# A change to a kernel

A Trainium2 kernel in Tile. Each change is traced through the code before it is run; then its result is given, and at the end why.

## The inputs

From the reference program:

~~~python
D_MODEL = 1024
BATCH = 1
SEQ = 1024
DEPTH = 2
CTX_LEN = 256
GRID_W = 64
N_EVEN = (DEPTH + 1) // 2
N_ODD = DEPTH // 2
NORM_EPS = 1e-6
F32 = jnp.float32
LRU_WIDTH = D_MODEL
LRU_HEADS = 8
LRU_HEAD_DIM = LRU_WIDTH // LRU_HEADS
LRU_CONV = 4
LRU_C = 8.0
S5_WIDTH = D_MODEL // 2
S5_GROUP = 16
S5_GROUPS = S5_WIDTH // S5_GROUP
S5_STATE = 64
S5_DT_MIN = 1e-3
S5_DT_MAX = 1e-1
EVEN_SPLITS = (LRU_WIDTH, 2 * LRU_WIDTH, 2 * LRU_WIDTH + S5_WIDTH)
EVEN_IN = 2 * LRU_WIDTH + 2 * S5_WIDTH
EVEN_MIX = LRU_WIDTH + S5_WIDTH
MLA_HEADS = 8
MLA_Q_RANK = 384
MLA_KV_RANK = 256
MLA_NOPE = 128
MLA_ROPE = 64
MLA_V = 128
MLA_WIDTH = MLA_HEADS * MLA_V
MLA_SPLITS = (MLA_Q_RANK, MLA_Q_RANK + MLA_KV_RANK, MLA_Q_RANK + MLA_KV_RANK + MLA_ROPE)
MLA_IN = MLA_Q_RANK + MLA_KV_RANK + MLA_ROPE + MLA_WIDTH
MLA_SCALE = 1.0 / math.sqrt(MLA_NOPE + MLA_ROPE)
ROPE_AXIS = MLA_ROPE // 2
ROPE_BASE = 10000.0
Q_BLOCK = 128
kernel_name = 'hybrid_rglru_s5_mla_prefix_dit'
~~~

The reference program's inputs, by name, type and shape:

~~~text
x: float32 [1, 1024, 1024]
c: float32 [1, 1024]
ctx: float32 [1, 256, 1024]
c_ctx: float32 [1024]
norm_g: float32 [2, 1024]
mod_w: float32 [2, 1024, 3072]
mod_b: float32 [2, 3072]
ev_w_in: float32 [1, 1024, 3072]
lru_conv_w: float32 [1, 4, 1024]
lru_conv_b: float32 [1, 1024]
lru_wr: float32 [1, 2, 8, 128, 128]
lru_br: float32 [1, 2, 1024]
lru_wi: float32 [1, 2, 8, 128, 128]
lru_bi: float32 [1, 2, 1024]
lru_lam: float32 [1, 2, 1024]
s5_lam_re: float32 [1, 2, 32, 64]
s5_lam_im: float32 [1, 2, 32, 64]
s5_log_dt: float32 [1, 2, 32, 64]
s5_b_re: float32 [1, 2, 32, 64, 16]
s5_b_im: float32 [1, 2, 32, 64, 16]
s5_c_re: float32 [1, 2, 32, 16, 64]
s5_c_im: float32 [1, 2, 32, 16, 64]
s5_d: float32 [1, 32, 16]
s5_glu_w: float32 [1, 512, 512]
s5_glu_b: float32 [1, 512]
ev_w_out: float32 [1, 1536, 1024]
mla_w_in: float32 [1, 1024, 1728]
mla_q_norm: float32 [1, 384]
mla_w_uq: float32 [1, 384, 1536]
mla_kv_norm: float32 [1, 256]
mla_w_ukv: float32 [1, 256, 2048]
mla_w_out: float32 [1, 1024, 1024]
final_g: float32 [1024]
~~~

## The kernel

This version passes the check below. Parts that the changes do not touch are left out, as marked.

~~~python
import math
from contextlib import ExitStack
import numpy as np
import concourse.bass as bass
import concourse.tile as tile
from concourse import mybir
F32 = mybir.dt.float32
F32R = mybir.dt.float32r
AF = mybir.ActivationFunctionType
ALU = mybir.AluOpType
PSUM = bass.MemoryType.PSUM
DRAM = bass.MemoryType.DRAM
NCTX, NLAT, NT = 256, 1024, 1280
BLK = ((0, 256), (256, 512), (768, 512))
SEG = ((0, 256, 1), (256, 1024, 0))
CH, NCH = 8, 160
EXT = NCH + 32
MAGIC = 1.5 * 2.0 ** 23
TWO_PI = float(np.float32(6.283185))
ONE_PI = TWO_PI / 2
# ... lines 21 to 26 left out
def shape_constants():
# ... lines 28 to 35 left out
    kpow = np.stack([ang, mag], 1).astype(np.float32)
    c = np.arange(NCH)[None, :]
    tau = np.where(d == 0, c, np.where(c < 32, 31 - c, 191 - c)).astype(np.float32)
    dmask = np.zeros((4, 2, 16, 16), np.float32)
# ... lines 40 to 42 left out
    row = (t // 64).astype(np.float32)[:, None] * inv
# ... lines 44 to 50 left out
    return {
        "ident": ident, "sel": np.tile(np.eye(32, 2, dtype=np.float32), (4, 1)), "kpow": kpow, "tau": tau,
# ... lines 53 to 117 left out
class Kernel:
    def __init__(self, ctx, tc, t):
        self.tc, self.nc, self.t = tc, tc.nc, t
        self.const = ctx.enter_context(tc.tile_pool(name="const", bufs=1))
        self.dram = ctx.enter_context(tc.tile_pool(name="dram", bufs=1, space=DRAM))
# ... lines 123 to 126 left out
    def pool(self, name, side="left"):
        return self.tc.alloc_tile_pool(name=name, bufs=1, side=side, reuse_waits="tile")
    def tl(self, pool, shape, tag, bufs, dtype=F32):
        self.n += 1
        return pool.tile(shape, dtype, name=f"{tag}_{self.n}", tag=tag, bufs=bufs)
    def big(self, shape=(128, NT), dtype=F32, name="b"):
        self.n += 1
        return self.slots.tile(list(shape), dtype, name=f"{name}_{self.n}", tag="big", bufs=11)
    def far(self, shape=(128, NT), dtype=F32, name="f"):
        self.n += 1
        return self.rslots.tile(list(shape), dtype, name=f"{name}_{self.n}", tag="far", bufs=16)
# ... lines 138 to 141 left out
        return self.extra.tile(list(shape), dtype, name=f"{name}_{self.n}", tag="more", bufs=7)
    def bslot(self, shape=(128, NT), dtype=F32, name="s"):
        self.n += 1
        return self.bp.tile(list(shape), dtype, name=f"{name}_{self.n}", tag="b", bufs=8)
    def bank(self, shape, tag, bufs):
        n = math.prod(shape[1:])
        p = self.tl(self.ps, [128, 512], tag, bufs)[:, 0:n]
        if len(shape) == 2:
            return p
        names = "abc"[:len(shape) - 1]
        return p.rearrange(f"p ({' '.join(names)}) -> p {' '.join(names)}", **dict(zip(names, shape[1:])))
    def split(self, raw, pool, tag, bufs, shape):
        nc = self.nc
        self.n += 1
        hi = pool.tile(shape, F32R, name=f"{tag}_hi_{self.n}", tag=tag + "h", bufs=bufs)
        nc.scalar.copy(hi, raw)
        lo = pool.tile(shape, F32R, name=f"{tag}_lo_{self.n}", tag=tag + "l", bufs=bufs)
        nc.vector.tensor_sub(lo, raw, hi.bitcast(F32))
        return hi, lo
    def weights(self, src, k, n=128):
        return self.weight_parts(self.raw_weights(src, k, n))
    def raw_weights(self, src, k, n=128):
        self.n += 1
        raw = self.wp.tile([128, k, n], F32, name=f"wraw_{self.n}", tag="wraw", bufs=1)
        self.nc.sync.dma_start(raw, src)
        return raw
    def weight_parts(self, raw):
        return self.split(raw, self.wp, "w", 2, list(raw.shape))
# ... lines 170 to 173 left out
    def mm3(self, out, w, x, start, stop):
        mm = self.nc.tensor.matmul
        mm(out, w[0], x[0], start=start, stop=False)
        mm(out, w[0], x[1], start=False, stop=False)
        mm(out, w[1], x[0], start=False, stop=stop)
# ... lines 179 to 184 left out
    def load_const(self, *names):
        nc, t = self.nc, self.t
        for name in names:
            a = self.const.tile(list(t[name].shape), F32, name=f"c_{name}", tag=f"c_{name}")
            nc.sync.dma_start(a, t[name])
            setattr(self, name, a)
    def set_const(self):
        nc, c = self.nc, self.const
        self.ones = c.tile([128, 128], F32, name="ones")
        nc.vector.memset(self.ones, 1.0)
        self.ones_r = c.tile([128, 128], F32R, name="ones_r")
        nc.vector.tensor_copy(self.ones_r, self.ones)
        self.eps = c.tile([128, 1], F32, name="eps")
        nc.vector.memset(self.eps, EPS)
        self.anew = c.tile([128, EXT], F32, name="anew")
        nc.vector.memset(self.anew, 1.0)
        nc.vector.memset(self.anew[0:64, 0:1], 0.0)
        nc.vector.memset(self.anew[64:128, EXT - 1:EXT], 0.0)
        self.half_pi = c.tile([128, 1], F32, name="half_pi")
        nc.vector.memset(self.half_pi, math.pi / 2)
        self.cs = c.tile([128, 8, 32], F32, name="cs")
        nc.vector.memset(self.cs, 0.0)
        nc.scalar.activation(self.cs[:, :, 0:2], self.cT, AF.Silu)
        self.gneg = c.tile([128, 29], F32, name="gneg")
        nc.vector.tensor_scalar(self.gneg, self.gains[:, 0:29], -1.0, None, ALU.mult)
        self.mod = {}
        for layer, part in ((0, 0), (0, 1), (0, 2), (1, 0), (1, 1), (1, 2)):
            self.mod[layer, part] = c.tile([128, 2, 8], F32, name=f"mod{layer}{part}")
    def mod_load(self, runs, alloc):
        nc, t = self.nc, self.t
        tiles = []
        for j in range(4):
            m = alloc([128, 2, 512], name="mw")
            c0 = 0
            for layer, part, k0, nk in runs:
                a = part * 1024 + 128 * k0
                nc.sync.dma_start(m[:, :, c0:c0 + 128 * nk],
                                  t["mod_w"][layer, 256 * j:256 * j + 256, a:a + 128 * nk].rearrange("(a p) c -> p a c", a=2))
                c0 += 128 * nk
            tiles.append(m)
        return tiles
    def mod_unit(self, *a):
        for _ in self.mod_steps(*a):
            pass
    def mod_steps(self, runs, tiles, alloc, tag="s5", bufs=2):
        nc = self.nc
        pm = self.bank([128, 512], tag, bufs)
        for kt in range(8):
            g = 32 * (kt % 4)
            nc.tensor.matmul(pm[g:g + 32, :], self.cs[:, kt, :], tiles[kt // 2][:, kt % 2], start=(kt < 4), stop=(kt >= 4))
        row = alloc([128, 512], name="mrow")
        nc.vector.tensor_copy(row, pm)
        yield
        pt = self.bank([128, 4, 2], tag, bufs)
        for cc in range(4):
            nc.tensor.matmul(pt[:, cc], row[:, 128 * cc:128 * cc + 128], self.sel, start=True, stop=True)
        c0 = 0
        for layer, part, k0, nk in runs:
            for i in range(2):
                nc.vector.tensor_add(self.mod[layer, part][:, i, k0:k0 + nk], pt[:, c0:c0 + nk, i],
                                     self.mod_b[:, layer, part, k0:k0 + nk])
            c0 += nk
    def norm_scale(self, layer, k0, nk):
        sc = self.mod[layer, 1]
        g = self.gneg[:, 8 * layer + k0:8 * layer + k0 + nk]
        for i in range(2):
            self.nc.vector.scalar_tensor_tensor(sc[:, i, k0:k0 + nk], sc[:, i, k0:k0 + nk], 1.0, g, ALU.add, ALU.mult)
    def neg_rstd(self, banks, r, n):
        nc = self.nc
        for ps, s, z in banks:
            nc.scalar.activation(r[:, s:s + z], ps, AF.Ln, bias=self.eps, scale=1.0 / n)
        for ps, s, z in banks:
            e = r[:, s:s + z]
            t = self.row((128, z))
            nc.scalar.activation(e, e, AF.Exp, scale=-0.5)
            nc.scalar.activation(t, e, AF.Square, scale=math.sqrt(0.5 / n))
            nc.vector.scalar_tensor_tensor(t, ps, n * EPS, t, ALU.add, ALU.mult)
            nc.vector.scalar_tensor_tensor(e, t, -1.5, e, ALU.add, ALU.mult)
        return r
    def column_sums(self, acc, n=NT, tag="g", bufs=3):
        blocks = BLK if n == NT else [(s, min(512, n - s)) for s in range(0, n, 512)]
        banks = []
        for s, z in blocks:
            p = self.bank([128, z], tag, bufs)
            self.nc.tensor.matmul(p, self.ones, acc[:, s:s + z], start=True, stop=True)
            banks.append((p, s, z))
        return banks
    def token_rstd(self, accs, n, chans, tag="g", bufs=3):
        nc = self.nc
        nb = n // 128
        ps = self.bank([128, nb], tag, bufs)
        for j in range(nb):
            for i, acc in enumerate(accs):
                nc.tensor.matmul(ps[:, j:j + 1], acc[:, 128 * j:128 * j + 128], self.ones[:, 0:1],
                                 start=i == 0, stop=i == len(accs) - 1)
        return self.rstd_of(ps, chans), n
    def rstd_of(self, ps, chans):
        nc = self.nc
        nb = ps.shape[1]
        m = self.tl(self.const, [128, 3, 10], "rstd", 2)
        e, t, h = (m[:, i, 0:nb] for i in range(3))
        nc.scalar.activation(e, ps, AF.Sqrt, bias=self.eps, scale=1.0 / chans)
        nc.vector.tensor_scalar(h, ps, 0.5 / chans, 0.5 * EPS, ALU.mult, ALU.add)
        nc.vector.reciprocal(e, e)
        nc.vector.tensor_mul(t, e, e)
        nc.vector.tensor_mul(t, t, h)
        nc.vector.scalar_tensor_tensor(e, t, -1.5, e, ALU.add, ALU.mult)
        return e
    def spread(self, rstd, tag="g", bufs=3):
        e, n = rstd
        banks = []
        for s, z in BLK if n == NT else [(s, min(512, n - s)) for s in range(0, n, 512)]:
            p = self.bank([128, z], tag, bufs)
            for a in range(0, z, 128):
                j = (s + a) // 128
                self.nc.tensor.matmul(p[:, a:a + 128], e[:, j:j + 1].to_broadcast([128, 128]), self.ident, start=True, stop=True)
            banks.append((p, s, z))
        return banks
# ... lines 303 to 319 stand in the diff
        ts(n_, th, INV_2PI, MAGIC, ALU.mult, ALU.add)
        ts(n_, n_, -MAGIC, None, ALU.add)
        stt(u, n_, -C1, th, ALU.mult, ALU.add)
        stt(u, n_, -C2, u, ALU.mult, ALU.add)
        stt(u, n_, -C3, u, ALU.mult, ALU.add)
        ts(u, u, INV_2PI, None, ALU.mult)
# ... lines 326 to 352 stand in the diff
        nc.vector.reciprocal(den, den)
# ... lines 354 to 364 stand in the diff
        nc.vector.memset(bb[:, :, 32], 0.0)
        vx = lambda *shape: self.tl(sp, [128, *shape], "vx", 4)
        b_r, b_i = vx(32, 16), vx(32, 16)
        for k, b in enumerate((b_r, b_i)):
            nc.sync.dma_start(b, t["s5bc"][:, k])
        f_r, f_i = bc(fr, 16), bc(fi, 16)
        for k, (p, q, op) in enumerate(((b_r, b_i, ALU.subtract), (b_i, b_r, ALU.add))):
            y1, y2 = vx(32, 16), vx(32, 16)
            tt(y1, f_r, p, ALU.mult)
            tt(y2, f_i, q, ALU.mult)
            tt(bb[:, k, 0:32], y1, y2, op)
        return Pre, Pim, bb, ccp
    def s5_phases(self):
        nc = self.nc
        self.phdr = self.dram.tile([16, 128, 3, 2, NCH], F32, name="phdr")
        for q in range(4):
            v, n, m = (self.big([128, 8, NCH], name=a) for a in ("phase", "cosine", "negsin"))
            turn = self.s5_u8[:, 8 * q:8 * q + 8].unsqueeze(2).to_broadcast([128, 8, NCH])
            nc.vector.tensor_tensor(v, turn, self.tau.unsqueeze(1).to_broadcast([128, 8, NCH]), ALU.mult)
            nc.vector.tensor_scalar(n, v, MAGIC, -MAGIC, ALU.add, ALU.add)
            nc.vector.tensor_sub(v, v, n)
            yield
            nc.scalar.activation(n, v, AF.Abs)
            nc.scalar.activation(m, v, AF.Sin, scale=-TWO_PI)
            nc.scalar.activation(v, v, AF.Sin, scale=TWO_PI)
            nc.scalar.activation(n, n, AF.Sin, scale=-TWO_PI, bias=self.half_pi)
            for i, a in enumerate((n, v, m)):
                nc.gpsimd.dma_start(self.phdr[4 * q:4 * q + 4, :, i].rearrange("b p g c -> p b (g c)"),
                                  a.rearrange("p (b g) c -> p b (g c)", b=4))
            yield
    def s5_weights(self, Pre, Pim, bb, ccp):
        nc, sp = self.nc, self.sp
        tt, stt = nc.vector.tensor_tensor, nc.vector.scalar_tensor_tensor
        scr = self.s5scr = self.dram.tile([16, 128, 4, 2, 128], F32, name="s5scr")
        seq = self.s5seq = self.dram.tile([32, 16, 256], F32, name="s5seq")
        vx = lambda *shape: self.tl(sp, [128, *shape], "vx", 4)
        b4 = lambda a, m: a.unsqueeze(2).to_broadcast([128, 4, m, 16])
        p4 = lambda a: a.unsqueeze(3).to_broadcast([128, 4, a.shape[2], 16])
        for Q in range(8):
            gs = slice(4 * Q, 4 * Q + 4)
            if Q % 4 == 0:
                Kt = self.tl(sp, [128, 4, 144], "s5K", 1)
                pads = []
                for k in range(2):
                    p = self.tl(sp, [128, 16, 32], "pad", 2)
                    nc.gpsimd.memset(p, 0.0)
                    hg = slice(4 * Q, 4 * Q + 16)
                    nc.vector.tensor_copy(p[0:64, :, 0:16], bb[0:64, k, hg])
                    nc.vector.tensor_copy(p[64:128, :, 16:32], bb[64:128, k, hg])
                    pads.append(p)
            Vs = []
            for k in range(2):
                V, x = vx(4, 8, 16), vx(4, 8, 16)
                pr, pi = p4(Pre[:, gs, 0:8]), p4(Pim[:, gs, 0:8])
                tt(x, pi, b4(bb[:, 1 - k, gs], 8), ALU.mult)
                tt(V, pr, b4(bb[:, k, gs], 8), ALU.mult)
                Vs.append((V, x))
                yield
            for k, (V, x) in enumerate(Vs):
                tt(V, V, x, ALU.subtract if k == 0 else ALU.add)
                pt = self.bank([128, 4, 128], "s5", 2)
                for g in range(4):
                    nc.tensor.transpose(pt[:, g], V[:, g].rearrange("p j h -> p (j h)"), self.ident)
                st = self.tl(sp, [128, 4, 128], "st", 2)
                nc.scalar.copy(st, pt)
                self.stores.append((scr[2 * Q:2 * Q + 2, :, k].rearrange("b p g n -> p b g n"),
                                    st.rearrange("p (b g) n -> p b g n", b=2)))
                yield
            Cs = []
            for k in range(2):
                C, x = vx(4, 9, 16), vx(4, 9, 16)
                pr, pi = p4(Pre[:, gs, 8:17]), p4(Pim[:, gs, 8:17])
                tt(x, pi, b4(ccp[:, 1 - k, gs], 9), ALU.mult)
                tt(C, pr, b4(ccp[:, k, gs], 9), ALU.mult)
                Cs.append((C, x))
                yield
            for k, (C, x) in enumerate(Cs):
                if k == 0:
                    tt(C, C, x, ALU.subtract)
                else:
                    stt(C, C, -1.0, x, ALU.mult, ALU.subtract)
                for b in range(2):
                    self.stores.append((scr[2 * Q + b, :, 2 + k],
                                        C[:, 2 * b:2 * b + 2, 1:9].rearrange("p g m h -> p g (m h)")))
                yield
            Cs = [C for C, _ in Cs]
            pk = self.bank([128, 144], "s5", 2)
# ... lines 452 to 454 left out
                for k in range(2):
                    C = Cs[k][:, g4].rearrange("p m h -> p (m h)")
                    nc.tensor.matmul(o[:, 16:144], pads[k][:, g % 16], C[:, 16:144], start=(k == 0), stop=(k == 1))
                for k in range(2):
                    both = bb[:, k, g:g + 2].rearrange("p g h -> p (g h)")
                    nc.tensor.matmul(o[:, 0:16], both, Cs[k][:, g4, 0], start=(k == 0), stop=(k == 1))
            nc.scalar.copy(Kt[:, Q % 4], pk)
            stt(Kt[:, Q % 4, 0:16], self.dmask, self.s5d[:, Q:Q + 1], Kt[:, Q % 4, 0:16], ALU.mult, ALU.add)
            if Q % 4 == 3:
                dst = seq[4 * Q - 12:4 * Q + 4].rearrange("(q g) h n -> g h q n", g=4)
                for g4 in range(4):
                    a = 32 * g4
                    self.stores.append((dst[g4, :, :, 128:256], Kt[a:a + 16, :, 0:128]))
                    self.stores.append((dst[g4, :, :, 0:128], Kt[a + 16:a + 32, :, 16:144]))
            yield
    def start(self, outs):
        nc, t = self.nc, self.t
        mp = self.pool("mod0")
        mw = lambda shape, name: self.tl(mp, shape, name, 6)
        unit = lambda part, u: ((0, part, 4 * u, 4),)
        xt, xp, self.n0 = [], [], []
        def load_x(n):
            for kt in range(len(xt), len(xt) + n):
                x = self.big([128, NT], name="xT")
                nc.sync.dma_start(x, t["xT"][kt])
                xt.append(x)
        def raw(nt, alloc=None):
            if not alloc:
                return self.raw_weights(t["w_in"][nt], 8)
# ... lines 484 to 509 stand in the diff
            if kt:
                nc.vector.tensor_add(acc, acc, sq)
        def normed(kt):
            x = xt[kt]
            for s, z, i in SEG:
                e = slice(s, s + z)
                nc.vector.scalar_tensor_tensor(x[:, e], x[:, e], sc[:, i, kt:kt + 1], rs[:, e], ALU.mult, ALU.mult)
        def n_parts(kt):
            x = xt[kt]
            hi, lo = self.far(dtype=F32R, name="n0hi"), self.far(dtype=F32R, name="n0lo")
            for s, z, i in SEG:
                e = slice(s, s + z)
                b = sh[:, i, kt:kt + 1]
                nc.scalar.activation(hi[:, e], x[:, e], AF.Identity, bias=b)
# ... lines 524 to 533 stand in the diff
            for kt in range(8):
# ... lines 535 to 576 stand in the diff
            next(steps, None)
            self.norm_scale(0, 4, 4)
            m.append(self.mod_load(unit(0, 1), mw))
            next(run)
# ... lines 581 to 694 stand in the diff
    def w_in(self, nts, evacs=()):
        ws = [self.weights(self.t["w_in"][nt], 8) for nt in nts]
        ps = [[self.bank([128, z], tag, 3) for _, z in BLK] for tag, _ in zip(("mm", "g"), nts)]
        def part(w, p, b, kt):
            s, z = BLK[b]
            self.mm3(p[b], (w[0][:, kt], w[1][:, kt]), tuple(a[:, s:s + z] for a in self.n0[kt]), kt == 0, kt == 7)
        if len(nts) == 1:
            for b in range(3):
                for kt in range(8):
                    part(ws[0], ps[0], b, kt)
        else:
            for kt in range(8):
                for w, p in zip(ws, ps):
                    for b in range(3):
                        part(w, p, b, kt)
        for evac, p in zip(evacs, ps):
            for b, (s, z) in enumerate(BLK):
                evac(p[b], s, z)
        return ps
    def fill(self, n=1):
        for _ in range(n):
            if self.fillers:
                self.raw_in(*self.fillers.pop(0))
    def raw_in(self, nt, out):
        nc = self.nc
        self.w_in((nt,), (self.raw_evac(out),))
    def raw_evac(self, out):
        def evac(p, s, z):
            o = self.row((128, z))
            self.nc.scalar.copy(o, p)
            self.nc.sync.dma_start(out[:, s:s + z], o)
        return evac
    def lru_prep(self):
        nc = self.nc
        lam = self.lru[:, :, 5:7]
        sp = self.big([128, 4, 8, 2], name="lrusp")
        e, s, s2, q = (sp[:, i] for i in range(4))
        tt, ts, stt = nc.vector.tensor_tensor, nc.vector.tensor_scalar, nc.vector.scalar_tensor_tensor
        nc.scalar.activation(e, lam, AF.Abs)
        nc.scalar.activation(e, e, AF.Exp, scale=-1.0)
        ts(s, e, 2.0, None, ALU.add)
        nc.vector.reciprocal(s, s)
        tt(s, s, e, ALU.mult)
        tt(s2, s, s, ALU.mult)
        ts(q, s2, 1.0 / 17, 1.0 / 15, ALU.mult, ALU.add)
        for k in (13, 11, 9, 7, 5, 3, 1):
            tt(q, q, s2, ALU.mult)
            ts(q, q, 1.0 / k, None, ALU.add)
        tt(q, q, s, ALU.mult)
        ts(e, lam, -1.0, 0.0, ALU.mult, ALU.max)
        stt(q, q, 2.0, e, ALU.mult, ALU.add)
        self.lru_s = self.const.tile([128, 2, 8, 2], F32, name="lrus")
        ts(self.lru_s[:, 0], q, -8.0, None, ALU.mult)
        ts(self.lru_s[:, 1], q, 4.0, None, ALU.mult)
# ... lines 749 to 751 left out
    def conv_in(self, h, p, b):
        s, z = BLK[b]
        if b == 0:
            self.xa[h], self.us[h] = self.big(name="xa"), [self.big(name="u")]
        self.nc.scalar.copy(self.xa[h][:, s:s + z], p)
        self.nc.scalar.activation(self.us[h][0][:, s:s + z], p, AF.Identity, bias=self.lru[:, h, 4:5], scale=self.lru[:, h, 2:3])
    def conv_tap(self, h, i):
        k, d = ((0, -2), (1, -1), (3, 1))[i]
        x, u = self.xa[h], self.us[h][0]
        for s, z, _ in SEG:
            a, b = s + max(0, -d), s + z - max(0, d)
            self.nc.vector.scalar_tensor_tensor(u[:, a:b], x[:, a + d:b + d], self.lru[:, h, k:k + 1], u[:, a:b], ALU.mult, ALU.add)
    def conv_parts(self, h):
        del self.xa[h]
        self.us[h] += self.split_big(self.us[h][0])
    def convolve(self, h, banks):
        for b, p in enumerate(banks):
            self.conv_in(h, p, b)
        for i in range(3):
            self.conv_tap(h, i)
        self.conv_parts(h)
    def s5t(self, shape, tag, bufs=1):
        return self.tl(self.sp, shape, tag, bufs)
    def recurrences(self, steps):
        nc = self.nc
        stt, scan, tt, ts = (nc.vector.scalar_tensor_tensor, nc.vector.tensor_tensor_scan, nc.vector.tensor_tensor,
                             nc.vector.tensor_scalar)
        rv = lambda v, s, z: v[:, s:s + z][:, ::-1]
        class Head:
            def __init__(x, h):
                x.h, x.r, x.i, x.a, x.raw, x.gw = h, {}, {}, {}, {}, {}
            def U(x, d):
                x.raw[d] = self.tl(self.gp, [128, 2, 128], "gwraw", 2)
                nc.sync.dma_start(x.raw[d], self.t["gate_w"][x.h, :, 2 * d:2 * d + 2])
            def V(x, d):
                x.gw[d] = self.split(x.raw.pop(d), self.gp, "gw", 2, [128, 2, 128])
            def G(x, d, q):
                o = (x.i if q else x.r)[d] = self.big(name="ri"[q])
                hi, lo = self.us[x.h][1:]
# ... lines 791 to 825 left out
            def O(x):
                lo = self.big([128, NT], F32R, name="lo")
# ... lines 828 to 894 left out
        tiles = [("gate", *gates.pop(0))]
# ... lines 896 to 900 left out
        class Tiles:
            n, b, n_raw = 0, 0, 1
            raws, ws, ps = [], [self.first], {}
            def load(x):
                if x.n_raw < len(tiles):
                    kind, i, _ = tiles[x.n_raw]
                    src, k = {"glu": (t["glu_w"], 4), "out": (t["w_out"], 6)}.get(kind, (t["w_in"], 8))
                    src = src[i // 2, :, 6 * (i % 2):6 * (i % 2) + 6] if kind == "out" else src[i]
# ... lines 909 to 914 left out
            def P(x):
# ... lines 916 to 922 left out
                src = {"glu": lambda: x.y, "out": lambda: self.mix[6 * (i % 2):6 * (i % 2) + 6]}.get(kind, lambda: self.n0)()
# ... lines 924 to 950 left out
            def X(x, i):
# ... lines 952 to 988 left out
        def run(w, n):
# ... lines 990 to 1018 left out
    def split_big(self, m, width=NT, alloc=None):
        nc, alloc = self.nc, alloc or self.big
        hi = alloc([128, width], F32R, name="hi")
        nc.scalar.copy(hi, m)
        lo = alloc([128, width], F32R, name="lo")
        nc.vector.tensor_sub(lo, m, hi.bitcast(F32))
        return hi, lo
    def layer0(self):
# ... lines 1027 to 1032 left out
        self.slots = self.pool("L")
# ... lines 1034 to 1036 left out
        steps = self.start([urows(self.udr, i) for i in range(4)])
# ... lines 1038 to 1062 left out
    def out0(self, stream):
# ... lines 1064 to 1069 left out
        self.xrs, self.x1 = {}, {}
        load_xr(0)
        for dt in range(8):
            if dt < 6:
                mw = self.mod_load(runs[dt], self.big)
            if dt == 7:
                self.x1 = {i: self.load_x1(i) for i in range(3)}
            for i in range(6):
# ... lines 1078 to 1082 left out
                if i == 3 and dt < 6:
                    unit = self.mod_steps(runs[dt], mw, self.row)
# ... lines 1085 to 1091 left out
    def norm1(self):
# ... lines 1093 to 1095 left out
        for dt in range(8):
            al = self.far if dt < 6 else self.big
            hi = al([128, NT + 2], F32R, name="n1hi")
            lo = al([128, NT + 2], F32R, name="n1lo")
# ... lines 1100 to 1102 left out
            for s, z, i in ((0, 256, 1), (258, NLAT, 0)):
                e = slice(s, s + z)
                xs = x[:, 0:256] if i else x[:, 256:]
                sc = self.mod[1, 1][:, i, dt:dt + 1]
# ... lines 1107 to 1109 left out
    def proj1(self, nt, lat, spread=False, alloc=None):
# ... lines 1111 to 1114 left out
        bias = self.wp.tile([128, 2], F32, name=f"bias{nt}", tag="bias", bufs=4)
        off = NCTX if lat else 0
        if lat:
            blocks = [(256 + 342 * i, 342) for i in range(3)]
        else:
            blocks = [(0, 258), (258, 512), (770, 512)]
        ps = [self.bank([128, z], "mm", 3) for _, z in blocks]
# ... lines 1122 to 1125 left out
        for b, kt in order:
# ... lines 1127 to 1137 left out
    def low_rank(self, nts, lat, alloc=None):
# ... lines 1139 to 1142 left out
        for m, nt in enumerate(nts):
            o, bias = self.proj1(nt, lat, alloc=alloc)
# ... lines 1145 to 1147 left out
            if m == 0:
                acc = self.big([128, n], name="acc")
# ... lines 1150 to 1155 left out
    def normed(self, os, sums, n, g0, alloc):
        nc = self.nc
        r = self.neg_rstd(sums, self.big([128, n], name="rq"), 128 * len(os))
        res = []
        for m, o in enumerate(os):
            nc.vector.scalar_tensor_tensor(o, o, self.gneg[:, g0 + m:g0 + m + 1], r, ALU.mult, ALU.mult)
            res.append(self.split_big(o, n, alloc))
        return res
# ... lines 1164 to 1176 left out
    def layer1(self):
# ... lines 1178 to 1181 left out
        kr, bias = self.proj1(0, False, True)
# ... lines 1183 to 1200 left out
    def gate1(self, h):
        g, bias = self.proj1(6 + h, True)
        self.nc.scalar.activation(g, g, AF.Silu, bias=bias[:, 1:2])
# ... lines 1204 to 1240 left out
    def load_q(self, h):
        nc = self.nc
        halves = [slice(c, c + NLAT // 2) for c in (0, NLAT // 2)]
        raw = self.qraw()
# ... lines 1245 to 1249 left out
        yield [lambda e=e: part(e) for e in halves]
# ... lines 1251 to 1259 left out
        yield [lambda e=e: part_r(e) for e in halves]
# ... lines 1261 to 1264 left out
        return sg, self.big([128, NLAT], name="oh")
# ... lines 1266 to 1287 left out
    def attention(self):
# ... lines 1289 to 1293 left out
        mm = nc.tensor.matmul
        def products(u, e, d, s, z):
            h, p_ = u
            k, q, qr, _, _ = st[h]
            c0 = 256 * p_ + 128 * e
            qs, ks = slice(c0, c0 + 128), slice(s, s + z)
            mm(d, q[0][:, qs], k[0][:, ks], start=True, stop=False)
            mm(d, q[0][:, qs], k[1][:, ks], start=False, stop=False)
            mm(d, q[1][:, qs], k[0][:, ks], start=False, stop=False)
            mm(d, qr[:, qs], self.kr[0][:, ks], start=False, stop=False)
            mm(d, qr[:, qs], self.kr[1][:, ks], start=False, stop=True)
        class Unit:
# ... lines 1306 to 1322 left out
            def E(x, e):
                sm = x.sm[e]
# ... lines 1325 to 1330 left out
            def N(x, e):
                sm = x.sm[e]
# ... lines 1333 to 1360 left out
            def Z(x):
                h, p = x.u
                _, _, _, sg, o = st[h]
# ... lines 1364 to 1370 left out
        with self.tc.manual_schedule():
# ... lines 1372 to 1375 left out
            raw = {}
            def split(n):
                w[n] = self.weight_parts(raw.pop(n))
            made = {}
            for n in range(len(units) + 2):
# ... lines 1381 to 1383 left out
                if h < 7:
                    if p == 0:
# ... lines 1386 to 1388 left out
                        pair = h // 2 + 1
# ... lines 1390 to 1424 left out
        self.os, self.x2, self.acc2, self.wo, self.last_sq = {}, {}, {}, {}, ()
# ... lines 1426 to 1444 left out
    def load_wo(self, j):
        b, dt = divmod(j, 8)
        if j % 2:
            raw = self.qraw().rearrange("p (k n) -> p k n", n=128)
            self.nc.sync.dma_start(raw, self.t["w_o"][dt])
        else:
            raw = self.raw_weights(self.t["w_o"][dt], 8)
# ... lines 1452 to 1454 left out
    def wo_steps(self, j):
        nc = self.nc
        def part(i):
            if i == 0:
                if j % 4 < 2:
                    parts = (self.tl(self.wp, [128, 8, 128], n, 2, F32R) for n in ("wh", "wl"))
# ... lines 1461 to 1477 left out
        def products(k0):
            if not p:
                p.append(self.bank([128, z], "S", 4))
            w = self.wo[j]
            for kt in range(k0, k0 + 2):
                self.mm3(p[0], (w[0][:, kt], w[1][:, kt]), tuple(self.os[b, kt][:, i, e] for i in range(2)), kt == 0, kt == 7)
            if k0 == 6:
                x = self.x2[j][:, e]
                nc.vector.scalar_tensor_tensor(x, p[0], self.mod[1, 2][:, 0, dt:dt + 1], x, ALU.mult, ALU.add)
                if dt == 0:
                    self.acc2[b] = self.tl(self.at1, [128, 512], "v", 20)
                    nc.scalar.activation(self.acc2[b][:, e], x, AF.Square)
                else:
                    sq = self.tl(self.at2, [128, z], "ph", 3)
                    nc.scalar.activation(sq, x, AF.Square)
                    if j == 15 and e.start:
                        self.last_sq = (sq,)
                    else:
                        nc.vector.tensor_add(self.acc2[b][:, e], self.acc2[b][:, e], sq)
# ... lines 1497 to 1499 left out
        (r, _, _), = self.spread(rstd, "pv", 1)
# ... lines 1501 to 1510 left out
        half, parts = slice(0, 512), (slice(0, 256), slice(256, 512))
# ... lines 1512 to 1551 left out
def program(tc, t, upto=None):
    with ExitStack() as ctx:
        k = Kernel(ctx, tc, t)
        for phase in ((k.layer0, k.layer1), (k.attention, k.release)):
            with tc.tile_pool(name="ps", bufs=1, space=PSUM, reuse_waits="tile") as k.ps:
# ... lines 1557 to 1569 left out
~~~

## The check

Each version is built for the chip and then run in the instruction-level simulator with its race detector on. The run must end, and the outputs must be finite and agree with the reference within bounds. A version can fail by a data race, a semaphore race, a deadlock, NaN or inf, wrong values, a read of memory that it has not written, or a refusal by the build. The simulator fills memory that was never written with NaN and refuses most reads of bytes that still belong to an earlier tile. Tile gives a tile its slot at its first write; tiles of one tag take their slots in the order in which the code first writes them, while other ready work may be reordered; a deadlock over slots is found when the kernel is built.

## Change 1, to the kernel above

~~~diff
--- before.py
+++ after.py
@@ -303,17 +303,17 @@
     def s5_turns(self):
         nc, c = self.nc, self.const
         tt, ts, stt = nc.vector.tensor_tensor, nc.vector.tensor_scalar, nc.vector.scalar_tensor_tensor
-        LI, LD = self.s5p[:, 1], self.s5p[:, 2]
-        sm = self.big([128, 5, 32], name="s5a")
-        dt, lr, th, n_, u = (sm[:, i] for i in range(5))
-        self.s5_rho = c.tile([128, 32], F32, name="s5rho")
-        self.s5_u8 = c.tile([128, 32], F32, name="s5u8")
+        LR, LI, LD = self.s5p[:, 0], self.s5p[:, 1], self.s5p[:, 2]
         NP = 19
-        v, w, sn, hs = (self.big([128, 32, NP], name=n) for n in ("s5v", "s5w", "s5sin", "s5half"))
+        sm = self.far([128, 9, 32], name="s5a")
+        dt, lr, th, n_, u, den, nr, x1, x2 = (sm[:, i] for i in range(9))
+        self.s5_rho, self.s5_u8, self.s5_f = (c.tile([128, *z], F32, name=n)
+                                              for n, z in (("s5rho", (32,)), ("s5u8", (32,)), ("s5f", (2, 32))))
+        v, w, sn, hs = (self.far([128, 32, NP], name=n) for n in ("s5v", "s5w", "s5sin", "s5half"))
         bc = lambda a: a.unsqueeze(2).to_broadcast([128, 32, NP])
         kk = lambda i: self.kpow[:, i].unsqueeze(1).to_broadcast([128, 32, NP])
         nc.scalar.activation(dt, LD, AF.Exp)
-        tt(lr, self.s5p[:, 0], dt, ALU.mult)
+        tt(lr, LR, dt, ALU.mult)
         tt(w, bc(lr), kk(1), ALU.mult)
         nc.scalar.activation(w, w, AF.Exp)
         tt(th, LI, dt, ALU.mult)
@@ -326,27 +326,21 @@
         tt(v, bc(u), kk(0), ALU.mult)
         ts(sn, v, MAGIC, -MAGIC, ALU.add, ALU.add)
         tt(v, v, sn, ALU.subtract)
+        nc.scalar.activation(hs, v, AF.Sin, scale=ONE_PI)
+        nc.scalar.activation(sn, v, AF.Sin, scale=TWO_PI)
+        yield
         nc.vector.tensor_copy(self.s5_u8, v[:, :, 18])
         nc.vector.tensor_copy(self.s5_rho, w[:, :, 18])
-        nc.scalar.activation(hs, v, AF.Sin, scale=ONE_PI)
-        nc.scalar.activation(sn, v, AF.Sin, scale=TWO_PI)
         tt(hs, hs, hs, ALU.mult)
         ts(hs, hs, -2.0, 1.0, ALU.mult, ALU.add)
         tt(hs, hs, w, ALU.mult)
         tt(sn, sn, w, ALU.mult)
-        return hs, sn
-    def s5_small(self, hs, sn):
-        nc, t, sp = self.nc, self.t, self.sp
-        tt, ts = nc.vector.tensor_tensor, nc.vector.tensor_scalar
-        LR, LI = self.s5p[:, 0], self.s5p[:, 1]
-        sm = sp.tile([128, 7, 32], F32, name="s5small")
-        den, nr, fr, fi, x1, x2, _ = (sm[:, i] for i in range(7))
-        bc = lambda a, k: a.unsqueeze(2).to_broadcast([128, 32, k])
-        Pre, Pim = (sp.tile([128, 32, 19], F32, name=n) for n in ("s5pre", "s5pim"))
-        nc.vector.tensor_copy(Pre, hs)
-        nc.vector.tensor_copy(Pim, sn)
-        ts(nr, Pre[:, :, 17], -1.0, None, ALU.add)
-        ai = Pim[:, :, 17]
+        self.s5pow = self.dram.tile([2, 128, 32 * NP], F32, name="s5pow")
+        for i, p in enumerate((hs, sn)):
+            nc.gpsimd.dma_start(self.s5pow[i], p.rearrange("p g k -> p (g k)"))
+        yield
+        ts(nr, hs[:, :, 17], -1.0, None, ALU.add)
+        ai = sn[:, :, 17]
         tt(den, LR, LR, ALU.mult)
         tt(x1, LI, LI, ALU.mult)
         tt(den, den, x1, ALU.add)
@@ -354,11 +348,19 @@
         tt(x1, nr, LR, ALU.mult)
         tt(x2, ai, LI, ALU.mult)
         tt(x1, x1, x2, ALU.add)
-        tt(fr, x1, den, ALU.mult)
+        tt(self.s5_f[:, 0], x1, den, ALU.mult)
         tt(x1, ai, LR, ALU.mult)
         tt(x2, nr, LI, ALU.mult)
         tt(x1, x1, x2, ALU.subtract)
-        tt(fi, x1, den, ALU.mult)
+        tt(self.s5_f[:, 1], x1, den, ALU.mult)
+    def s5_small(self):
+        nc, t, sp = self.nc, self.t, self.sp
+        tt = nc.vector.tensor_tensor
+        bc = lambda a, k: a.unsqueeze(2).to_broadcast([128, 32, k])
+        Pre, Pim = (sp.tile([128, 32, 19], F32, name=n) for n in ("s5pre", "s5pim"))
+        for i, p in enumerate((Pre, Pim)):
+            nc.sync.dma_start(p.rearrange("p g k -> p (g k)"), self.s5pow[i])
+        fr, fi = self.s5_f[:, 0], self.s5_f[:, 1]
         ccp = sp.tile([128, 2, 32, 16], F32, name="s5c")
         nc.sync.dma_start(ccp, t["s5bc"][:, 2:4])
         bb = sp.tile([128, 2, 33, 16], F32, name="s5bb")
@@ -484,26 +486,28 @@
             r = alloc([128, 8, 128], name="wraw")
             nc.sync.dma_start(r, t["w_in"][nt])
             return r
-        def products(w, p, src, kt):
-            for b, (s, z) in enumerate(BLK):
+        GAP = ((0, 256), (258, 512), (770, 512))
+        WIDE = ((0, 258), *GAP[1:])
+        def products(w, p, src, kt, blocks):
+            for b, (s, z) in enumerate(blocks):
                 self.mm3(p[b], (w[0][:, kt], w[1][:, kt]), tuple(a[:, s:s + z] for a in src[kt]), kt == 0, kt == 7)
-        def pair(ws, src):
+        def pair(ws, src, blocks=BLK):
             ps = [[], []]
             for i in range(10):
                 for n, tag in enumerate(("mm", "g")):
                     k = i - 2 * n
                     if k == 0:
-                        ps[n] += [self.bank([128, z], tag, 3) for _, z in BLK]
+                        ps[n] += [self.bank([128, z], tag, 3) for _, z in blocks]
                     if 0 <= k < 8:
-                        products(ws[n], ps[n], src, k)
+                        products(ws[n], ps[n], src, k, blocks)
                 yield ps
         def x_parts(kt):
             x = xt[kt]
-            hi, lo = self.far(dtype=F32R, name="xhi"), self.far(dtype=F32R, name="xlo")
+            hi, lo = (self.far([128, NT + 2], F32R, n) for n in ("xhi", "xlo"))
             for s, z, i in SEG:
-                e = slice(s, s + z)
-                nc.scalar.activation(hi[:, e], x[:, e], AF.Copy, scale=sc[:, i, kt:kt + 1])
-                nc.vector.scalar_tensor_tensor(lo[:, e], x[:, e], sc[:, i, kt:kt + 1], hi.bitcast(F32)[:, e], ALU.mult, ALU.subtract)
+                e, g = slice(s, s + z), slice(s + 2 - 2 * i, s + z + 2 - 2 * i)
+                nc.scalar.activation(hi[:, g], x[:, e], AF.Copy, scale=sc[:, i, kt:kt + 1])
+                nc.vector.scalar_tensor_tensor(lo[:, g], x[:, e], sc[:, i, kt:kt + 1], hi.bitcast(F32)[:, g], ALU.mult, ALU.subtract)
             xp.append((hi, lo))
             sq = self.big([128, NT], name="sq") if kt else acc
             nc.scalar.activation(sq, x, AF.Square)
@@ -524,10 +528,14 @@
                 nc.vector.scalar_tensor_tensor(lo[:, e], x[:, e], b, hi.bitcast(F32)[:, e], ALU.add, ALU.subtract)
             self.n0.append((hi, lo))
         by_chunk = lambda a: a.rearrange("p (c j) -> p j c", j=CH)
-        def chunks(p, copy):
+        def chunks(p, copy, rs=None):
             o = self.big([128, CH, NCH], name="chunks")
             for q, (s, z) in zip(p, BLK):
-                copy(o[:, ::-1, s // CH:(s + z) // CH], by_chunk(q))
+                d = o[:, ::-1, s // CH:(s + z) // CH]
+                if rs is None:
+                    copy(d, by_chunk(q[:, 0:z]))
+                else:
+                    nc.vector.tensor_mul(d, by_chunk(q[:, 0:z]), by_chunk(rs[:, s:s + z]))
             return o
         def shift_of(w):
             p = self.bank([128, 4], "s5", 2)
@@ -535,42 +543,49 @@
                 nc.tensor.matmul(p, w[0][:, kt], parts[:, kt], start=kt == 0, stop=False)
                 nc.tensor.matmul(p, w[1][:, kt], parts[:, kt], start=False, stop=kt == 7)
             return p
-        def put(o, dst, shift=None):
-            if shift is not None:
-                bias = self.tl(self.const, [128, 2], "bias0", 2)
-                nc.vector.tensor_reduce(bias, shift.rearrange("p (a i) -> p i a", a=2), mybir.AxisListType.X, ALU.add)
-                for s, z, i in SEG:
-                    c = slice(s // CH, (s + z) // CH)
-                    nc.scalar.activation(o[:, :, c], o[:, :, c], AF.Identity, bias=bias[:, i:i + 1])
+        def bias_of(p, shift):
+            bias = self.tl(self.const, [128, 2], "bias0", 2)
+            if shift:
+                nc.vector.tensor_reduce(bias, p.rearrange("p (a i) -> p i a", a=2), mybir.AxisListType.X, ALU.add)
+            else:
+                nc.vector.tensor_copy(bias, p)
+            return bias
+        def put(o, dst, bias):
+            for s, z, i in SEG:
+                c = slice(s // CH, (s + z) // CH)
+                nc.scalar.activation(o[:, :, c], o[:, :, c], AF.Identity, bias=bias[:, i:i + 1])
             nc.gpsimd.dma_start(dst, o)
         with self.tc.manual_schedule():
-            self.load_const("cT")
+            self.load_const("s5p", "kpow", "cT", "sel", "mod_b", "gains")
+            self.set_const()
+            turns = self.s5_turns()
+            next(turns)
             m = [self.mod_load(unit(1, 0), mw)]
-            self.load_const("sel", "mod_b", "gains")
             raws = [raw(16)]
-            load_x(2)
+            load_x(1)
             raws.append(raw(17, self.big))
-            load_x(2)
+            load_x(3)
             m.append(self.mod_load(unit(1, 1), mw))
             load_x(4)
             self.load_const("ident")
-            self.load_const("s5p", "kpow", "tau", "lru", "dmask", "s5d")
-            self.set_const()
+            self.load_const("tau", "lru", "dmask", "s5d")
             sh, sc = self.mod[0, 0], self.mod[0, 1]
             self.mod_unit(unit(1, 0), m[0], self.row)
             self.norm_scale(0, 0, 4)
             ws = [self.weight_parts(raws[0])]
             acc = self.big([128, NT], name="acc0")
-            run = pair(ws, xp)
+            run = pair(ws, xp, GAP)
             x_parts(0)
             ws.append(self.weight_parts(raws[1]))
-            r = raw(0)
+            r = raw(18)
             m.append(self.mod_load(unit(0, 0), mw))
             next(run)
             x_parts(1)
             next(run)
             x_parts(2)
+            next(turns)
             x_parts(3)
+            next(turns, None)
             steps = self.mod_steps(unit(1, 1), m[1], self.row)
             next(steps)
             next(run)
@@ -581,114 +596,97 @@
             x_parts(4)
             x_parts(5)
             next(run)
+            w2 = [self.split(r, mp, "wx", 2, [128, 8, 128])]
+            r = raw(19)
             x_parts(6)
             x_parts(7)
             steps = self.mod_steps(unit(0, 0), m[2], self.row)
             next(run)
             next(steps)
-            hi = self.big(dtype=F32R, name="acchi")
-            nc.scalar.copy(hi, acc)
-            lo = self.far(dtype=F32R, name="acclo")
-            nc.vector.tensor_sub(lo, acc, hi.bitcast(F32))
             next(run)
             next(steps, None)
-            rs = self.far(name="rs0")
+            rs = self.big(name="rs0")
             sums = []
-            def sum_of(b, tag, bufs):
+            def sum_of(b):
                 s, z = BLK[b]
-                p = self.bank([128, z], tag, bufs)
-                for i, e in enumerate((hi, lo)):
-                    nc.tensor.matmul(p, self.ones_r, e[:, s:s + z], start=i == 0, stop=i == 1)
+                p = self.bank([128, z], "s5", 2)
+                nc.tensor.matmul(p, self.ones, acc[:, s:s + z], start=True, stop=True)
                 sums.append((p, s, z))
-            sum_of(1, "s5", 2)
-            sum_of(2, "s5", 2)
             ps = next(run)
-            o = [chunks(ps[0], nc.vector.tensor_copy)]
+            sum_of(1)
+            sum_of(2)
+            o = [chunks(ps[0], nc.scalar.copy)]
             self.neg_rstd(sums, rs, 1024)
             next(run)
-            sum_of(0, "mm", 3)
+            sum_of(0)
             self.neg_rstd(sums[2:], rs, 1024)
             ps = next(run)
+            o.append(chunks(ps[1], None, rs))
+            w2.append(self.split(r, mp, "wx", 2, [128, 8, 128]))
+            r = raw(0)
+            m.append(self.mod_load(unit(2, 0), mw))
+            run = pair(w2, xp, WIDE)
             steps = self.mod_steps(unit(0, 1), m[3], self.row)
             next(steps)
-            normed(0)
             next(steps, None)
             parts = self.const.tile([128, 8, 2, 2], F32R, name="shparts")
             shT = sh.rearrange("p i k -> p k i")
             nc.vector.tensor_copy(parts[:, :, 0], shT)
             nc.vector.tensor_sub(parts[:, :, 1], shT, parts.bitcast(F32)[:, :, 0])
-            normed(1)
-            n_parts(0)
-            o.append(chunks(ps[1], nc.scalar.copy))
-            shifts = [shift_of(w) for w in ws]
-            w2 = [self.split(r, mp, "wx", 2, [128, 8, 128])]
-            r = raw(1)
+            for kt in range(8):
+                for k in range(2):
+                    nc.scalar.copy(xp[kt][k][:, 256:258], parts[:, kt, k])
+            nc.vector.tensor_mul(o[0][:, ::-1], o[0][:, ::-1], by_chunk(rs))
+            normed(0)
             w3 = []
-            run = pair(w2, self.n0)
-            for k in range(2):
-                nc.vector.tensor_mul(o[k][:, ::-1], o[k][:, ::-1], by_chunk(rs))
-            normed(2)
-            n_parts(1)
-            for i in range(8):
+            for i in range(10):
                 ps = next(run)
                 if i == 0:
-                    w2.append(self.split(r, mp, "wx", 2, [128, 8, 128]))
-                    r = raw(18)
-                    m.append(self.mod_load(unit(2, 0), mw))
-                if i == 2:
+                    for k in range(2):
+                        put(o[k], outs[k], bias_of(shift_of(ws[k]), True))
                     m.append(self.mod_load(unit(2, 1), mw))
-                if i < 5:
-                    normed(i + 3)
-                if i < 6:
-                    n_parts(i + 2)
-                if i in (5, 7):
+                if i < 7:
+                    normed(i + 1)
+                if i in (2, 5):
+                    w3.append(self.weight_parts(r))
+                    r = raw(1 if i == 2 else 20)
+                if i in (5, 8):
                     next(steps, None)
-                if i in (4, 6):
-                    steps = self.mod_steps(unit(2, i // 2 - 2), m[2 + i // 2], self.row)
+                if i in (4, 7):
+                    steps = self.mod_steps(unit(2, (i - 4) // 3), m[4 + (i - 4) // 3], self.row)
                     next(steps)
-                if 1 <= i < 3:
-                    put(o[i - 1], outs[i - 1], shifts[i - 1])
-                if i in (5, 7):
-                    w3.append(self.weight_parts(r))
-                    r = raw(19 if i == 5 else 20)
-                if i == 6:
-                    powers = self.s5_turns()
-            phases = self.s5_phases()
-            next(phases)
-            self.xa, self.us = {}, {}
-            for b, p in enumerate(ps[0]):
-                self.conv_in(0, p, b)
-            for _ in range(2):
-                next(phases)
+                if i >= 2:
+                    n_parts(i - 2)
+                if i in (7, 9):
+                    k = i // 2 - 1
+                    bias = bias_of(ps[k - 2][0][:, 256:258], False)
+                    o.append(chunks(ps[k - 2], None, rs))
+                    put(o[k], outs[k], bias)
+            run = pair(w3, self.n0)
+            self.lru_prep()
             mp.release()
             self.gp = self.pool("gw")
             self.sp = self.pool("setup")
-            next(run)
-            ps = next(run)
-            for b, p in enumerate(ps[1]):
-                self.conv_in(1, p, b)
-            for h in range(2):
-                for i in range(3):
-                    self.conv_tap(h, i)
-                self.conv_parts(h)
-                for _ in range(2):
-                    next(phases)
-            run = pair(w3, self.n0)
-            small = None
+            self.xa, self.us = {}, {}
+            phases = self.s5_phases()
             for i in range(10):
                 ps = next(run)
                 if i == 1:
-                    small = self.s5_small(*powers)
-                if i == 2:
-                    self.lru_prep()
+                    small = self.s5_small()
+                if i < 8:
+                    next(phases)
                 if i == 7:
                     self.first = [self.tl(self.wp, [128, 8, 128], t, 2, F32R) for t in ("wh", "wl")]
                     nc.scalar.copy(self.first[0], r)
                     nc.vector.tensor_sub(self.first[1], r, self.first[0].bitcast(F32))
                 if i in (7, 9):
-                    put(chunks(ps[i // 2 - 3], nc.scalar.copy), outs[i // 2 - 1])
-            for _ in phases:
-                pass
+                    h = i // 2 - 3
+                    for b, p in enumerate(ps[h]):
+                        self.conv_in(h, p, b)
+                    for k in range(3):
+                        self.conv_tap(h, k)
+            for h in range(2):
+                self.conv_parts(h)
         return self.s5_weights(*small)
     def row(self, shape=(128, 512), name="row"):
         return self.tl(self.rp, list(shape), "row", 2)
~~~

### Trace

1. Hunks, in diff order.
 - `s5_turns`: becomes a generator. Its scratch moves from `big` to five `far` tiles. It adds const `s5_f` and DRAM `s5pow`, and takes over the den/fr/fi arithmetic.
 - `s5_small`: loads Pre/Pim from `s5pow` and reads `s5_f`; `s5small` goes.
 - `products`/`pair`: take `blocks`; GAP and WIDE are new.
 - `x_parts`: tiles of NT+2 columns with a gap at 256:258.
 - `chunks`: optional multiply by `rs`. `put` is split into `bias_of` and `put`.
 - Schedule: constants come first. Tiles 18 and 19 are projected from `xp` with the shift in two extra columns; tiles 0 and 1 go last. `rs` moves to `big`, and the sums use `self.ones` on `acc`. conv, phases and lru_prep are moved.

2. Constants. Does anything run before its load? `set_const` reads `cT` and `gains`, both in the first `load_const`. The first part of `turns` reads `s5p` and `kpow`, also there. `tau`, `lru`, `dmask`, `s5d` and `ident` come later. Their readers (`s5_phases`, `lru_prep`, `conv_in`, `conv_tap`, `s5_weights` and later code) are all after that load. `mod_unit` reads `sel` and `mod_b`, loaded. Closed.

3. `turns` by part. Part 1 ends after the two Sin calls on `hs` and `sn`. Part 2 writes `s5_u8` and `s5_rho` from column 18, finishes `hs` and `sn`, and stores them to `s5pow[i]`: [128, 608] against 32*19 = 608. Part 3 only reads `hs` and `sn` (column 17), so the stores in flight have no later writer except slot reuse, which Tile orders. `den`, `nr`, `x1` and `x2` are slices 5 to 8 of a nine-row tile, each written before its read. `next(turns)` is called three times, so `s5_f` is complete. `s5_small` keeps no use of `ts`, `LR` or `LI`; its `fr` and `fi` are `s5_f[:, 0]` and `[:, 1]`, [128, 32]. The generator's `c.tile(..., name=n)` gives separate tiles if the tag follows the name; the `mod` loop in `set_const` has the same form with six live tiles at bufs=1, so it must.

4. `far`, 16 slots. First writes: 5 for S5, then x_parts(0), (1), (2) make 11, x_parts(3) makes 13, and then turns ends. x_parts(4) makes 15; x_parts(5) hi takes the 16th, and its lo is the 17th and needs an S5 slot. All S5 readers are by then issued: ACT and DVE work, and gpsimd DMAs that wait for nothing later. In the second run, trip i reads xp[i] for n=0 and xp[i-2] for n=1, so after trip i xp[i-2] is dead. `n_parts(i - 2)` then takes two slots. First at i=2 (xp[0]), middle i=5 (xp[3]), last i=9 (xp[7]). It never asks for more than was freed. S5 tiles are 2432 bytes, below 5128. The two extra columns are small; whether the pool was already sized by `norm1` stands in omitted lines.

5. `big`, 11 slots. Eight xT, raw 17 and `acc` make 10; the first sq is the 11th, and raw 17 is released by `weight_parts(raws[1])`. At the sums: 8 xT, `acc`, o[0], `rs` = 11. Does o[1] block? It is the 12th. `acc` is last read by `sum_of(0)`, issued before `chunks(ps[1], None, rs)`. That matmul needs an "s5" bank held by sums 1 or 2, freed by the first `neg_rstd`, which stands earlier on ACT and DVE. No loop. o[2] at i=7 comes after o[0] and o[1] were stored at i=0 and after n_parts(0) to (4) ended five xT. In the third run the phases take three slots per q; xa, u and the splits come later with the xT gone.

6. First run's trips: ten yields. Calls: i0 after x_parts(0), i1 after (1), i2 after (3), i3 after norm_scale, i4 after (5), i5 after (7), i6, then `ps = next(run)` is i7, where ps[0] has k=7. i8 follows, then i9 with ps[1] complete. Each trip's xp exists. `sum_of` follows all squares; fp32 `ones` against fp32 `acc` is the operand form of `column_sums`.

7. Gap columns. For i=1, g is 0:256; for i=0, g is 258:1282. GAP reads (0,256), (258,512), (770,512): all written, nothing from 256:258. Before WIDE's (0,258), `nc.scalar.copy(xp[kt][k][:, 256:258], parts[:, kt, k])` fills hi and lo for all eight kt, [128, 2] each, F32R into F32R. It rewrites nothing that GAP read. Thus bank 0 columns 256 and 257 hold W^T·sh for i=0 and 1. `bias_of(ps[k - 2][0][:, 256:258], False)` copies them in that order and `put` indexes `bias[:, i]`. Signs: sc and rs are both negated, so their product is positive, and the bias is added after `rs`, as wanted.

8. `chunks` with `rs`: `q[:, 0:z]` takes 256 of 258 columns in bank 0; the other blocks are whole. The multiply has one PSUM and one SBUF input; the Trainium skill's PSUM page warns only of two from PSUM. o[0] is copied raw, then multiplied in place once; o[1], o[2] and o[3] are multiplied on evacuation. No double scaling. At i=7 and 9, k = 2 and 3, ps[0] and ps[1], outs[2] and outs[3]. WIDE's 258 columns fit a bank of 512.

9. Weights and the sync queue. raw order is 16, 17 (big), 18, 19, 0, 1, 20 on one `wraw` slot, each after the split of the one before. Could the queue lock behind `mw` (6 slots, 4 per unit)? raw(19) stands behind m[3], whose last two loads wait for m[2]'s matmuls, issued after trip i5, ahead of the split of raw(19). raw(1), queued at i=2, stands behind m[5], which waits for m[4]'s matmuls at i=4; its split is at i=5. m[4]'s matmuls need only products of trips up to 4 and an "s5" bank freed by `bias_of` at i=0. raw(0), split at i=2, was queued before m[4]. No cycle.
 `w` has two slots: ws[0] and ws[1] end with `shift_of` at i=0; w3 takes them at i=2 and 5; `first` takes w3[0]'s after its last product at trip 7.

10. Mod units: i=4 uses m[4], finished at i=5; i=7 uses m[5], finished at i=8, where the finish test precedes the creation. `mp.release()` follows all readers of mw and wx in code order, and the new pools wait by tile.

11. Third run: w3 is [0, 1], so `conv_in(h, ...)` with h = 7//2-3 = 0 and 9//2-3 = 1 gets the right banks. The phases have 8 yields and are called for i<8; nothing follows the last. `s5_small` at i=1 reads `s5pow` long after its stores, through a DRAM tile that Tile tracks.

12. Weighing. No fault survives. Riskiest is the gap columns read by WIDE, closed by the 16 copies before `normed(0)`; next is the queue order around m[5] and raw(1), closed by the i=4 matmuls. The omitted pool lines leave a little doubt. The forecast is that the version would pass.

Verdict before the run: it passes the check (chance of passing: 86 in 100).

### Result

The version passed the check.

## Why change 1 passed

A near version deadlocked:

~~~text
DeadlockException: Deadlock detected!
Tile xT_21_175 (needed by I-176, InstDMACopy from kernel.py::481) is waiting for a slot of tag 'big' of pool 'L' (bufs=11); all of that tag's slots are held by s5a_1_121, s5half_5_128, s5sin_4_127, s5v_2_125, s5w_3_126, wraw_12_157, xT_11_155, xT_13_159, xT_14_161, xT_15_163, xT_20_173.
If the tiles on a line above must be live at the same time, raise bufs= for their tag or give some of them another tag.
  line 1564, in kernel: with tile.TileContext(nc) as tc:
~~~

From that version to this one:

~~~diff
--- before.py
+++ after.py
@@ -306,9 +306,9 @@
         LR, LI, LD = self.s5p[:, 0], self.s5p[:, 1], self.s5p[:, 2]
         NP = 19
-        sm = self.big([128, 9, 32], name="s5a")
+        sm = self.far([128, 9, 32], name="s5a")
         dt, lr, th, n_, u, den, nr, x1, x2 = (sm[:, i] for i in range(9))
         self.s5_rho, self.s5_u8, self.s5_f = (c.tile([128, *z], F32, name=n)
                                               for n, z in (("s5rho", (32,)), ("s5u8", (32,)), ("s5f", (2, 32))))
-        v, w, sn, hs = (self.big([128, 32, NP], name=n) for n in ("s5v", "s5w", "s5sin", "s5half"))
+        v, w, sn, hs = (self.far([128, 32, NP], name=n) for n in ("s5v", "s5w", "s5sin", "s5half"))
         bc = lambda a: a.unsqueeze(2).to_broadcast([128, 32, NP])
         kk = lambda i: self.kpow[:, i].unsqueeze(1).to_broadcast([128, 32, NP])
~~~

The place where this version could most easily break is the eleven-slot `big` tag during the loads. In order, `load_x(1)`, `raw(17, self.big)`, `load_x(3)` and `load_x(4)` claim nine slots. `acc` takes the tenth and the first `sq` the eleventh, so everything fits.

What keeps it so is `sm = self.far([128, 9, 32], name="s5a")`, together with `self.far` for `s5v`, `s5w`, `s5sin` and `s5half`. These five are first written in the first `next(turns)`. `s5v` and `s5w` are last read in the second one, and the other three live until `next(turns, None)`, which stands after `x_parts(3)`. In `far` they meet only `xhi`/`xlo` until then: at most 5 + 8 = 13 of 16.

The near version drew them from `big`. Its message lists the eleven holders: five S5 tiles, `wraw_12_157` and five `xT`. The sixth, `xT_21_175`, waits.

Likely cycle, as the message names the waiting load and the holders but not what keeps the holders live: `acc`, later in the tag, cannot be placed before `xT_21_175`. The Square of `x_parts(0)` therefore stalls, and with it the later ACT copy of `weight_parts(raws[1])` that would free `wraw_12_157`, and the rest of `turns`.

The deciding rule is that inside `manual_schedule` an instruction that waits for a slot holds up everything written after it on its engine, while tiles of one tag are first written in code order. The slot count comes from the code and the message.

On a chip. No chip run of this version is shown, and a pass in the simulator leaves that open.

The trace in hindsight. Steps 4 and 5 decided it: S5 scratch counted in `far`, and eight `xT`, `wraw`, `acc` and `sq` as eleven in `big`.

One undercount and one false size, both harmless. Step 5: "n_parts(0) to (4) ended five xT". At i=7, `n_parts(i - 2)` runs before `put`, so `n_parts(0)` to (5) ended six. Step 4: "S5 tiles are 2432 bytes". Four are; `s5a` is 9*32*4 = 1152.

Step 3 inferred that the tag follows the name, and step 4 left pool sizing to omitted lines. The pass settles both for this build, along with the queue-order question that step 9 closed by argument.

To carry over. When scratch that stays live across a generator's yields is put in a slot tag, count that tag's tiles in first-write order up to the scratch's last reader, and check that no tile needed to reach that reader waits for a slot that only that reader, or work held up behind the waiting tile, frees.
